# A change to a kernel

A Trainium2 kernel in raw Bass. Each change is traced through the code before it is run; then its result is given, and at the end why.

## The inputs

From the reference program:

~~~python
D_MODEL = 2048
BATCH = 1
SEQ = 256
DEPTH = 2
HEAD_DIM = 128
SB_HEADS = 6
RET_HEADS = 4
DSA_HEADS = 6
D_SB = SB_HEADS * HEAD_DIM
D_RET = RET_HEADS * HEAD_DIM
D_DSA = DSA_HEADS * HEAD_DIM
D_MIX = D_SB + D_RET + D_DSA
KV_RANK = 256
IDX_HEADS = 8
IDX_DIM = 64
IDX_SCALE = IDX_DIM ** -0.5 * IDX_HEADS ** -0.5
TOPK_MAX = 256
Q_BLOCK = 128
RET_CHUNK = 128
N_EXPERTS = 16
N_GROUPS = 4
EXPERTS_PER_GROUP = N_EXPERTS // N_GROUPS
TOP_K_EXPERTS = 2
D_FF_EXPERT = 512
LN_EPS = 1e-5
RMS_EPS = 1e-6
GN_EPS = 1e-6
DEEPNORM_ALPHA = (2 * DEPTH) ** 0.25
DEEPNORM_BETA = (8 * DEPTH) ** -0.25
SPLITS = (D_SB, D_SB, D_SB,
          D_RET, D_RET, D_RET, D_RET,
          D_DSA, KV_RANK, IDX_HEADS * IDX_DIM, IDX_DIM, IDX_HEADS)
D_IN = sum(SPLITS)
kernel_name = 'hybrid_sb_ret_dsa_grouped_moe_deepnorm'
_drawn_inputs = setup_inputs
def setup_inputs(seed: int = 0) -> dict:
    key = jax.random.key(seed)
    ks = jax.random.split(key, 16)
    f32 = jnp.float32
    nrm = lambda k, shp, sc: jax.random.normal(k, shp, f32) * sc
    return {
        'x': nrm(ks[0], (BATCH, SEQ, D_MODEL), 1.0),
        'w_in': nrm(ks[1], (DEPTH, D_MODEL, D_IN), D_MODEL ** -0.5),
        'w_kv_up': nrm(ks[2], (DEPTH, KV_RANK, DSA_HEADS * 2 * HEAD_DIM), KV_RANK ** -0.5),
        'kv_norm_g': 1.0 + nrm(ks[3], (DEPTH, KV_RANK), 0.02),
        'ret_gn_g': 1.0 + nrm(ks[4], (DEPTH, D_RET), 0.02),
        'w_o': nrm(ks[5], (DEPTH, D_MIX, D_MODEL), D_MIX ** -0.5 * DEEPNORM_BETA),
        'ln1_g': 1.0 + nrm(ks[6], (DEPTH, D_MODEL), 0.02),
        'ln1_b': nrm(ks[7], (DEPTH, D_MODEL), 0.02),
        'w_router': nrm(ks[8], (D_MODEL, N_EXPERTS), D_MODEL ** -0.5),
        'w_gate': nrm(ks[9], (DEPTH, N_EXPERTS, D_MODEL, D_FF_EXPERT), D_MODEL ** -0.5),
        'w_up': nrm(ks[10], (DEPTH, N_EXPERTS, D_MODEL, D_FF_EXPERT), D_MODEL ** -0.5),
        'w_down': nrm(ks[11], (DEPTH, N_EXPERTS, D_FF_EXPERT, D_MODEL), D_FF_EXPERT ** -0.5 * DEEPNORM_BETA),
        'ln2_g': 1.0 + nrm(ks[12], (DEPTH, D_MODEL), 0.02),
        'ln2_b': nrm(ks[13], (DEPTH, D_MODEL), 0.02),
    }
def setup_inputs(seed=0):
    import zlib
    import numpy as np
    out = dict(_drawn_inputs(seed))
    spreads = {}
    factors = {'kv_norm_g': 3.618}
    for name, (base, spread) in spreads.items():
        noise = np.random.default_rng([zlib.crc32(name.encode()), seed]).standard_normal(out[name].shape)
        drawn = base * np.exp(spread * noise) if base else spread * noise
        out[name] = __import__('jax').numpy.asarray(drawn.astype(out[name].dtype))
    for name, factor in factors.items():
        out[name] = (out[name] * factor).astype(out[name].dtype)
    return out
~~~

## The kernel

This version passes the check below. Parts that the changes do not touch are left out, as marked.

~~~python
from contextlib import ExitStack
import concourse.bass as bass
from concourse import mybir
F32 = mybir.dt.float32
I32 = mybir.dt.int32
U32 = mybir.dt.uint32
ALU = mybir.AluOpType
ACT = mybir.ActivationFunctionType
AX_X = mybir.AxisListType.X
P = 128
D_MODEL, SEQ, DEPTH = 2048, 256, 2
TILES = SEQ // P
HEAD_DIM = 128
SB_HEADS, RET_HEADS, DSA_HEADS = 6, 4, 6
KV_RANK, IDX_HEADS, IDX_DIM = 256, 8, 64
TOPK = min(256, SEQ // 4)
N_EXPERTS, N_GROUPS, D_FF = 16, 4, 512
PER_GROUP = N_EXPERTS // N_GROUPS
LN_EPS, RMS_EPS, GN_EPS = 1e-5, 1e-6, 1e-6
ALPHA = (2 * DEPTH) ** 0.25
SCALE = HEAD_DIM ** -0.5
IDX_SCALE = IDX_DIM ** -0.5 * IDX_HEADS ** -0.5
NEG = -1.0e30
TAKEN = -3.0e38
C_SBQ = 0
C_SBK = C_SBQ + SB_HEADS * HEAD_DIM
C_SBV = C_SBK + SB_HEADS * HEAD_DIM
C_RQ = C_SBV + SB_HEADS * HEAD_DIM
C_RK = C_RQ + RET_HEADS * HEAD_DIM
C_RV = C_RK + RET_HEADS * HEAD_DIM
C_RG = C_RV + RET_HEADS * HEAD_DIM
C_DQ = C_RG + RET_HEADS * HEAD_DIM
C_CKV = C_DQ + DSA_HEADS * HEAD_DIM
C_QI = C_CKV + KV_RANK
C_KI = C_QI + IDX_HEADS * IDX_DIM
C_W = C_KI + IDX_DIM
D_IN = C_W + IDX_HEADS
KT = D_MODEL // P
NW = 512
KU = 4
CHUNK_UNITS = KT // KU
RING = 8
CHUNKS = [10, 11, 9, 8, 0, 1, 2, 5, 6, 4, 7, 3]
WO_CHUNKS = D_MODEL // NW
IN_UNITS = len(CHUNKS) * CHUNK_UNITS
WO_UNITS = WO_CHUNKS * CHUNK_UNITS
EXPERT_UNITS = 3 * CHUNK_UNITS
MOE = IN_UNITS + WO_UNITS
SLOTS = P
ROWS = 2 * SEQ
COUNTS = 4 * N_EXPERTS + 2
OVER_W, OVER_X, OVER_PE, OVER_ACT, OVER_DVE, OVER_LINK = 16 * EXPERT_UNITS, 32, 10, 6, 5, 3
RT_END = 5 * D_MODEL + 8 * TILES * N_EXPERTS
PAIRS = N_EXPERTS // 2 - 1
PAIR_UNITS = 2 * EXPERT_UNITS
LAYER_UNITS = IN_UNITS + WO_UNITS + N_EXPERTS * EXPERT_UNITS
LAYER_TURNS = LAYER_UNITS // RING
FRONT_0 = MOE
FRONT_ODD = FRONT_0 + 2 * CHUNK_UNITS
BACK_EVEN = FRONT_ODD + 2 * CHUNK_UNITS
FRONT_EVEN = BACK_EVEN + CHUNK_UNITS
BACK_ODD = FRONT_EVEN + 2 * CHUNK_UNITS
LAST = PAIRS * PAIR_UNITS
BACK_LAST = BACK_EVEN + LAST + CHUNK_UNITS
TRI = 3 * P
MOST_OVERS = DEPTH * (ROWS // (SLOTS + 1))
T_ID = 0
T_SUM = T_ID + P
T_NONE = T_SUM + P
T_STRICT = T_NONE + P
T_NSTRICT = T_STRICT + P
T_CAUSAL = T_NSTRICT + P
T_DECAY = T_CAUSAL + P
T_COS = T_DECAY + RET_HEADS * TRI
T_SIN = T_COS + TILES * HEAD_DIM
T_RANK = T_SIN + TILES * HEAD_DIM
T_COLS = T_RANK + N_EXPERTS
T_SLOT = T_COLS
T_ALL = T_SLOT + SLOTS
WO_ORDER = [(n, q) for n in (0, 1) for q in (0, 3)] + [(n, q) for n in (0, 1) for q in (1, 2)]
WO_ORDER += [(n, q) for n in range(2, WO_CHUNKS) for q in (0, 3, 1, 2)]
def width(n):
    return min(NW, D_IN - n * NW)
# ... lines 84 to 97 left out
    sb = []
# ... lines 99 to 134 left out
STEPS = plan()
DRAIN = {"qiT": "act", "ckvT": "dve", "kiT": "act", "idx": "act", "kv": "act", "dqT": "dve", "log": "dve",
         "pT": "act", "out": "dve", "sbT": "act", "z": "dve", "arg": "act", "sbo": "act", "rT": "dve",
         "rs": "dve", "ro": "dve", "ryT": "dve"}
FILLS = [s for s in STEPS if s[0] in DRAIN]
FILL_AT = {s: n for n, s in enumerate(FILLS)}
BANKS = 4
def reads(kind, h):
    return {"idx": [("qiT", h // 4), ("kiT", 0)], "kv": [("ckvT", 0)], "log": [("kv", h), ("dqT", h)],
            "out": [("pT", h)], "z": [("sbT", h)], "arg": [("sbT", h)], "rs": [("rT", h)],
            "sbo": [("arg", h)], "ro": [("rs", h)]}.get(kind, [])
DRAINS = {e: sum(DRAIN[s[0]] == e for s in FILLS) for e in ("act", "dve")}
DRAIN_AT = {s: sum(DRAIN[r[0]] == DRAIN[s[0]] for r in FILLS[:n + 1]) for n, s in enumerate(FILLS)}
ACT_LINKS = 16
DVE_LINKS = 184
POOL_LINKS = 7
XT_FILLS = TILES * KT // 4
NORMS = 4
(N_CKV, N_RET, N_LN1, N_LN2) = range(NORMS)
def trunk(nc, x, w_in, w_kv_up, kv_norm_g, ret_gn_g, w_o, ln1_g, ln1_b, w_router,
          w_gate, w_up, w_down, ln2_g, ln2_b, tables, out):
    with ExitStack() as ctx:
        def sb(name, *shape):
            return ctx.enter_context(nc.sbuf_tensor(name, [P, *shape], F32))
        def sem(name):
            return ctx.enter_context(nc.semaphore(name))
        ring = sb("ring", RING, KU, NW)
        xs = sb("xs", TILES, D_MODEL)
        xT = sb("xT", KT, SEQ)
# ... lines 164 to 166 left out
        tab = sb("tab", T_COLS)
        wr = sb("wr", KT, N_EXPERTS)
        gn_col = sb("gn_col", RET_HEADS)
        kvg_col = sb("kvg_col", KV_RANK // P)
        dkv = sb("dkv", 2, 4 * P)
        dp = sb("dp", 2, TRI)
        sba = sb("sba", SB_HEADS, TRI)
        ra = sb("ra", RET_HEADS, TRI)
        sel = sb("sel", TRI)
        st = sb("st", TILES, 4, 6)
        mv = sb("mv", TILES * RET_HEADS, 2)
        var = sb("var", TILES * RET_HEADS)
        rstd = sb("rstd", TILES * RET_HEADS)
# ... lines 180 to 184 left out
        place = ctx.enter_context(nc.sbuf_tensor("place", [P, 2 * TILES], U32))
        overs = sb("overs", 1)
        counts = ctx.enter_context(nc.sbuf_tensor("counts", [P, COUNTS], I32))
# ... lines 188 to 194 left out
        ln_g, ln_b = proj[:, 0:D_MODEL], proj[:, D_MODEL:2 * D_MODEL]
# ... lines 196 to 204 left out
        pp = [ctx.enter_context(nc.psum_tensor(f"pp{i}", [P, NW], F32)) for i in range(4)]
        pb = [ctx.enter_context(nc.psum_tensor(f"pb{i}", [P, NW], F32)) for i in range(BANKS)]
        consts_in = sem("consts_in")
        x_in = sem("x_in")
        slot_in = sem("slot_in")
        hot_ready = sem("hot_ready")
        layer_in = sem("layer_in")
        lnp_in = sem("lnp_in")
        unit_in = [sem(f"unit_in{i}") for i in range(RING)]
        slots_free = sem("slots_free")
        xt_filled = sem("xt_filled")
        xt_copied = sem("xt_copied")
# ... lines 217 to 231 left out
        var_ready = sem("var_ready")
        root_ready = sem("root_ready")
        mix_added = sem("mix_added")
        x_ready = sem("x_ready")
        route_filled = sem("route_filled")
        rexp_ready = sem("rexp_ready")
        rmax_ready = sem("rmax_ready")
# ... lines 239 to 241 left out
        sorted_out = sem("sorted_out")
        xg_in = [sem(f"xg_in{i}") for i in range(2)]
        xw_filled = sem("xw_filled")
# ... lines 245 to 258 left out
        out_done = sem("out_done")
        act_link = sem("act_link")
        dve_link = sem("dve_link")
# ... lines 262 to 264 left out
        ident = tab[:, T_ID:T_ID + P]
        def freed(l, unit):
            return l * LAYER_UNITS + (RING + unit + 1)
        def wait_drained(eng, l, *steps):
            for which, semaphore in (("act", act_drained), ("dve", dve_drained)):
                at = [DRAIN_AT[s] for s in steps if DRAIN[s[0]] == which]
                if at:
                    eng.wait_ge(semaphore, l * DRAINS[which] + max(at))
        def wait_filled(eng, l, step):
            eng.wait_ge(filled, l * len(FILLS) + FILL_AT[step] + 1)
        def bank(step):
            return pb[FILL_AT[step] % BANKS]
        def wait_apart(eng, semaphore, value):
            eng.wait_ge(semaphore, value)
            eng.sem_inc(waited, 1)
        def col(c, t, n=P):
            return pr[:, t, c:c + n]
        def kvn(r):
            return cols(C_CKV + r * P)
        def cols(c):
            return pr[:, :, c:c + P]
        x_sorted = nc.dram_tensor("x_sorted", (ROWS + SLOTS, D_MODEL), F32, kind="Internal").ap()
        y_sorted = nc.dram_tensor("y_sorted", (ROWS + SLOTS, D_MODEL), F32, kind="Internal").ap()
        def window(eng, e, table):
            return eng.value_load(counts[0:1, bass.ds(e + table * N_EXPERTS, 1)], min_val=0, max_val=ROWS)
        def tokens(eng, e):
            return eng.value_load(counts[0:1, bass.ds(e + N_EXPERTS, 1)], min_val=0, max_val=SEQ)
        def overs_before(eng, e):
            return eng.value_load(counts[0:1, bass.ds(e + 3 * N_EXPERTS, 1)], min_val=0, max_val=MOST_OVERS)
        def most_tokens(eng):
            return eng.value_load(counts[0:1, COUNTS - 2:COUNTS - 1], min_val=0, max_val=SEQ)
        block = ctx.enter_context(nc.Block())
        @block.sync
        def _(sp):
            sp.sem_inc(over_x, 16)
            with sp.Fori(0, DEPTH) as l:
                g = 0
                def unit(src, dst, base, g):
                    if g % RING == 0:
                        wait_apart(sp, slots_free, base + g + 1)
                    else:
                        sp.wait_ge(slots_free, base + g + 1)
                    sp.dma_start(dst, src).then_inc(unit_in[g % RING], 16)
# ... lines 308 to 318 left out
                def front(e, u, pair):
                    for i, w in enumerate((w_gate, w_up)):
                        for q in range(CHUNK_UNITS):
                            src = w[bass.ds(l * N_EXPERTS + e, 1), q * KU * P:(q + 1) * KU * P, :]
                            unit(src.rearrange("a (k p) n -> p (a k) n", p=P), ring[:, u % RING, :, :],
                                 l * LAYER_UNITS + pair * PAIR_UNITS, u)
                            u += 1
                def back(e, u, pair):
                    for c in range(WO_CHUNKS):
                        src = w_down[bass.ds(l * N_EXPERTS + e, 1), :, c * NW:(c + 1) * NW]
                        unit(src.rearrange("a (k p) n -> p (a k) n", p=P), ring[:, u % RING, :, :],
                             l * LAYER_UNITS + pair * PAIR_UNITS, u)
                        u += 1
# ... lines 332 to 342 left out
                with sp.If(most > SLOTS):
                    wait_apart(sp, slots_free, (l + 1) * LAYER_UNITS + RING)
                    wait_apart(sp, y_out, (l + 1) * (16 * N_EXPERTS) + 32)
                    with sp.Fori(0, N_EXPERTS) as e:
                        n = tokens(sp, e)
                        with sp.If(n > SLOTS):
# ... lines 349 to 357 left out
                            for q in range(CHUNK_UNITS):
                                src = w_down[bass.ds(l * N_EXPERTS + e, 1), q * P:(q + 1) * P, :]
                                sp.dma_start(ring[:, q, :, :].rearrange("p k n -> p (k n)"),
                                             src.rearrange("a p n -> p (a n)")).then_inc(over_w, 16)
                            wait_apart(sp, over_dve, (m + 1) * OVER_DVE)
                            sp.dma_start(y_sorted[bass.ds(first, SLOTS), :], yb[0]).then_inc(over_x, 16)
                            wait_apart(sp, over_w, (m + 1) * OVER_W)
                            wait_apart(sp, over_x, (m + 1) * OVER_X + 16)
            sp.wait_ge(x_ready, 4 * DEPTH + 1)
            sp.dma_start(out.rearrange("a (t p) d -> p (a t) d", p=P), xs[:, :, :]).then_inc(out_done, 16)
            sp.wait_ge(out_done, 16)
        @block.gpsimd
        def _(pool):
            links = [0]
            pool.wait_ge(consts_in, 32)
            for table in (x_sorted, y_sorted):
                pool.dma_start(table[ROWS:ROWS + SLOTS, :], x[0, 0:SLOTS, :]).then_inc(y_out, 16)
            pool.wait_ge(y_out, 32)
            with pool.Fori(0, DEPTH) as l:
                def link(ins):
                    links[0] += 1
                    ins.then_inc(pool_link, 1)
                    pool.wait_ge(pool_link, l * POOL_LINKS + links[0])
# ... lines 381 to 388 left out
                        def table(first, n):
                            return tab[:, first:first + n].unsqueeze(1).broadcast_to([P, RET_HEADS, n])
# ... lines 391 to 407 left out
                def load(e, par):
                    first = window(pool, e, 0)
                    wait_apart(pool, xw_filled, (l * N_EXPERTS + e) * 4)
                    pool.dma_start(xg[par], x_sorted[bass.ds(first, SLOTS), :]).then_inc(xg_in[par], 16)
                def store(e, par):
                    first = window(pool, e, 0)
                    n = l * N_EXPERTS + e
                    wait_apart(pool, y_copied, n * 4 + 6)
                    wait_apart(pool, y_out, n * 16 + 32)
                    pool.dma_start(y_sorted[bass.ds(first, SLOTS), :], yb[par]).then_inc(y_out, 16)
# ... lines 418 to 430 left out
                for t in range(TILES):
                    for c in range(2):
                        pool.indirect_dma_start(
                            (xg, yb)[t][c], None, y_sorted,
                            bass.IndirectOffsetOnAxis(ap=place[:, c * TILES + t:c * TILES + t + 1], axis=0)).then_inc(
                                back_in[2 * t + c], 16)
            assert links[0] == POOL_LINKS, links
        @block.scalar
        def _(act):
            act.dma_start(tab[:, :], tables[:, 0:T_COLS]).then_inc(consts_in, 16)
            act.dma_start(wr[:, :, :], w_router.rearrange("(k p) e -> p k e", p=P)).then_inc(consts_in, 16)
            act.dma_start(xs[:, :, :], x.rearrange("a (t p) d -> p (a t) d", p=P)).then_inc(x_in, 16)
            act.sem_inc(hT_ready, 1)
            act.sem_inc(xw_copied, 1)
            links = [0]
            with act.Fori(0, DEPTH) as l:
                def link(ins):
                    links[0] += 1
                    ins.then_inc(act_link, 1)
                    act.wait_ge(act_link, l * ACT_LINKS + links[0])
                def root(which, n):
                    act.wait_ge(var_ready, l * NORMS + which + 1)
                    link(act.activation(rstd[:, 0:n], var[:, 0:n], ACT.Ln))
                    act.activation(rstd[:, 0:n], rstd[:, 0:n], ACT.Exp, scale=-0.5).then_inc(root_ready, 1)
                def copy_xT(i):
                    for f in range(XT_FILLS):
                        t, k = f // (KT // 4), f % (KT // 4) * 4
                        act.wait_ge(xt_filled, l * (2 * XT_FILLS) + (i * XT_FILLS + f + 1))
                        act.activation(xT[:, k:k + 4, t * P:(t + 1) * P],
                                       pb[f % BANKS][:, :].rearrange("p (k s) -> p k s", k=4),
                                       ACT.Copy).then_inc(xt_copied, 1)
                act.wait_ge(xt_filled, l * (2 * XT_FILLS) + 1)
                act.dma_start(kvup[:, :, :],
                              w_kv_up[bass.ds(l, 1)].rearrange("a (r p) n -> p (a r) n", p=P)).then_inc(layer_in, 16)
                act.dma_start(kvg_col[:, :],
                              kv_norm_g[bass.ds(l, 1)].rearrange("a p r -> (a p) r")).then_inc(layer_in, 16)
                act.dma_start(gn_col[:, :],
                              ret_gn_g[bass.ds(l, 1)].rearrange("a p h -> (a p) h")).then_inc(layer_in, 16)
                copy_xT(0)
                for kind, h in STEPS:
# ... lines 471 to 530 left out
                act.wait_ge(filled, (l + 1) * len(FILLS))
                act.dma_start(ln_g, ln1_g[bass.ds(l, 1)].broadcast_to([P, D_MODEL])).then_inc(lnp_in, 16)
                act.dma_start(ln_b, ln1_b[bass.ds(l, 1)].broadcast_to([P, D_MODEL])).then_inc(lnp_in, 16)
                act.dma_start(slot, tables[:, T_SLOT:T_SLOT + SLOTS]).then_inc(slot_in, 16)
                root(N_LN1, TILES)
                copy_xT(1)
                act.dma_start(ln_g, ln2_g[bass.ds(l, 1)].broadcast_to([P, D_MODEL])).then_inc(lnp_in, 16)
                act.dma_start(ln_b, ln2_b[bass.ds(l, 1)].broadcast_to([P, D_MODEL])).then_inc(lnp_in, 16)
                act.wait_ge(rmax_ready, l + 1)
                act.activation(rt[:, 1], rt[:, 0], ACT.Exp).then_inc(rexp_ready, 1)
                def copy_window(e, par):
                    for f in range(4):
                        act.wait_ge(xw_filled, (l * N_EXPERTS + e) * 4 + (f + 5))
                        act.activation(xT[:, 4 * f:4 * f + 4, par * P:(par + 1) * P],
                                       pb[3][:, :].rearrange("p (k s) -> p k s", k=4), ACT.Copy).then_inc(xw_copied, 1)
                def front(e, par, u, pair, more=True):
                    if more:
                        copy_window(e + 1, 1 - par)
                    n = l * N_EXPERTS + e
                    act.wait_ge(slots_free, l * LAYER_UNITS + pair * PAIR_UNITS + (RING + u + CHUNK_UNITS))
                    act.wait_ge(hT_filled, n + 1)
                    act.activation(sg[par], pp[2 * par][:, :], ACT.Exp, scale=-1.0).then_inc(gate_exp, 1)
                def back(e, par):
                    act.wait_ge(hT_filled, l * N_EXPERTS + e + 3)
                    act.activation(hT[par], pb[0][:, :], ACT.Copy).then_inc(hT_ready, 1)
# ... lines 556 to 584 left out
        def _(pe):
            pe.sem_inc(slots_free, RING)
            pe.sem_inc(hT_filled, 2)
            pe.sem_inc(xw_filled, 4)
            pe.wait_ge(consts_in, 32)
            pe.wait_ge(x_in, 16)
            mm = pe.matmul
            with pe.Fori(0, DEPTH) as l:
                def transpose_x(i):
                    for f in range(XT_FILLS):
                        t, k = f // (KT // 4), f % (KT // 4) * 4
                        if f >= BANKS:
                            pe.wait_ge(xt_copied, l * (2 * XT_FILLS) + (i * XT_FILLS + f - BANKS + 1))
                        for j in range(4):
                            last = pe.transpose(pb[f % BANKS][:, j * P:(j + 1) * P],
                                                xs[:, t, (k + j) * P:(k + j + 1) * P], ident)
                        last.then_inc(xt_filled, 1)
                def project_out(u):
                    n, q = WO_ORDER[u]
                    if n >= 2 and q == 0:
                        pe.wait_ge(mix_added, l * WO_CHUNKS + n - 1)
                    i = (IN_UNITS + u) % RING
                    pe.wait_ge(unit_in[i], l * (16 * LAYER_TURNS) + 16 * ((IN_UNITS + u) // RING + 1))
                    for t in range(TILES):
                        for kk in range(KU):
                            last = mm(pp[2 * (n % 2) + t][:, :], yT[:, q * KU + kk, t * P:(t + 1) * P],
                                      ring[:, i, kk, :], start=(q == 0 and kk == 0), stop=(q == 2 and kk == KU - 1))
                    last.then_inc(slots_free, 1)
                pe.wait_ge(x_ready, l * 4 + 1)
                transpose_x(0)
                pe.wait_ge(xt_copied, l * (2 * XT_FILLS) + XT_FILLS)
                for kind, h in STEPS:
                    step = (kind, h)
                    if kind in DRAIN:
                        f = FILL_AT[step]
                        wait_drained(pe, l, *FILLS[max(f - BANKS, 0):max(f - BANKS + 1, 0)], *reads(kind, h))
                        b = bank(step)
                    if kind == "proj":
# ... lines 623 to 719 left out
                    elif kind == "ro":
# ... lines 721 to 724 left out
                        mm(b[:, P:SEQ], a[:, SEQ:TRI], col(C_RV + h * P, 1), start=False,
                           stop=True).then_inc(filled, 1)
                    elif kind == "ryT":
                        pe.wait_ge(gn_ready, l + 1)
                        for j in range(4):
                            last = pe.transpose(b[:, j * P:(j + 1) * P],
                                                ro[:, j % 2, (2 * h + j // 2) * P:(2 * h + j // 2 + 1) * P], ident)
                        last.then_inc(filled, 1)
                pe.wait_ge(x_ready, l * 4 + 3)
                transpose_x(1)
                pe.wait_ge(xt_copied, (l + 1) * (2 * XT_FILLS))
                for t in range(TILES):
                    for k in range(KT):
# ... lines 738 to 749 left out
                def window_part(e, par, f):
                    n = l * N_EXPERTS + e
                    if f == 0:
                        pe.wait_ge(xg_in[par], landed(e, par))
                    pe.wait_ge(xw_copied, n * 4 + (f + 1))
                    for j in range(4):
                        k = 4 * f + j
                        last = pe.transpose(pb[3][:, j * P:(j + 1) * P], xg[par][:, k * P:(k + 1) * P], ident)
                    last.then_inc(xw_filled, 1)
                def landed(e, par):
                    if par:
                        return l * (16 * N_EXPERTS // 2) + (e - 1) * 8 + 16
                    return l * (16 * (N_EXPERTS // 2 - 1)) + e * 8
                def wait_unit(u, pair):
                    pe.wait_ge(unit_in[u % RING], l * (16 * LAYER_TURNS) + pair * (16 * PAIR_UNITS // RING)
                               + 16 * (u // RING + 1))
                def front(e, par, u, pair, more=True):
                    n = l * N_EXPERTS + e
                    pe.wait_ge(xw_copied, n * 4 + 5)
                    pe.wait_ge(h_ready, n + 1)
                    for w in range(2):
                        for q in range(CHUNK_UNITS):
                            wait_unit(u, pair)
                            for kk in range(KU):
                                k = q * KU + kk
                                last = mm(pp[2 * par + w][:, :], xT[:, k, par * P:(par + 1) * P],
                                          ring[:, u % RING, kk, :], start=(k == 0), stop=(k == KT - 1))
                            last.then_inc(slots_free, 1)
                            u += 1
                            if w == 0 and more:
                                window_part(e + 1, 1 - par, q)
                def turn(e, par):
                    n = l * N_EXPERTS + e
                    pe.wait_ge(h_ready, n + 3)
                    pe.wait_ge(hT_ready, n + 1)
                    for k in range(4):
                        last = pe.transpose(pb[0][:, k * P:(k + 1) * P], sg[par][:, k * P:(k + 1) * P], ident)
                    last.then_inc(hT_filled, 1)
                def back(e, par, u, pair):
                    n = l * N_EXPERTS + e
                    pe.wait_ge(hT_ready, n + 2)
                    for c in range(WO_CHUNKS):
                        pe.wait_ge(y_copied, n * 4 + (c + 1))
                        wait_unit(u + c, pair)
                        for k in range(KU):
                            last = mm(pb[1 + c % 2][:, :], hT[par][:, k * P:(k + 1) * P],
                                      ring[:, (u + c) % RING, k, :], start=(k == 0), stop=(k == KU - 1))
                        last.then_inc(slots_free, 1)
# ... lines 798 to 857 left out
        def _(dve):
            links = [0]
            dve.wait_ge(consts_in, 32)
            dve.wait_ge(x_in, 16)
            dve.sem_inc(h_ready, 2)
            dve.memset(overs[:, :], 0.0)
            dve.sem_inc(y_copied, 2)
            dve.sem_inc(x_ready, 1)
            with dve.Fori(0, DEPTH) as l:
                def link(ins, alone=False):
                    links[0] += 1
                    ins.then_inc(dve_link, 1)
                    if alone:
                        wait_apart(dve, dve_link, l * DVE_LINKS + links[0])
                    else:
                        dve.wait_ge(dve_link, l * DVE_LINKS + links[0])
                def ask_root(n, variance, eps):
                    dve.tensor_scalar(var[:, 0:n], variance, eps, None, ALU.add).then_inc(var_ready, 1)
                def take_root(which, n):
                    dve.wait_ge(root_ready, l * NORMS + which + 1)
                    link(dve.tensor_tensor(nt[:, 0:n], rstd[:, 0:n], rstd[:, 0:n], ALU.mult))
                    link(dve.tensor_tensor(nt[:, 0:n], nt[:, 0:n], var[:, 0:n], ALU.mult))
                    link(dve.tensor_scalar(nt[:, 0:n], nt[:, 0:n], -0.5, 1.5, ALU.mult, ALU.add))
                    link(dve.tensor_tensor(rstd[:, 0:n], rstd[:, 0:n], nt[:, 0:n], ALU.mult))
                def layer_norm(which, i):
                    for t in range(TILES):
                        link(dve.bn_aggr(mv[:, t, :], st[:, t, :, :].rearrange("p a b -> p (a b)")), alone=True)
                    ask_root(TILES, mv[:, 0:TILES, 1], LN_EPS)
                    take_root(which, TILES)
                    dve.wait_ge(lnp_in, l * 64 + 32 * (i + 1))
                    for t in range(TILES):
                        link(dve.tensor_scalar(xs[:, t, :], xs[:, t, :], mv[:, t, 0:1], rstd[:, t:t + 1],
                                               ALU.subtract, ALU.mult))
                        link(dve.tensor_tensor(xs[:, t, :], xs[:, t, :], ln_g, ALU.mult))
                        dve.tensor_tensor(xs[:, t, :], xs[:, t, :], ln_b, ALU.add).then_inc(x_ready, 1)
                for kind, h in STEPS:
                    step = (kind, h)
                    if kind == "ckvn":
# ... lines 896 to 1016 left out
                for n in range(WO_CHUNKS):
# ... lines 1018 to 1021 left out
                    last.then_inc(mix_added, 1)
                    dve.wait_ge(mix_added, l * WO_CHUNKS + n + 1)
                    for t in range(TILES):
                        link(dve.bn_stats(st[:, t, n, :], xs[:, t, n * NW:(n + 1) * NW]), alone=True)
                layer_norm(N_LN1, 0)
                dve.wait_ge(route_filled, l + 1)
                lg, pe_, c1, c2, c3, gr, m1, m2 = (rt[:, i] for i in range(8))
                link(dve.tensor_copy(lg, pb[1][:, 0:TILES * N_EXPERTS].rearrange("p (t e) -> p t e", t=TILES)))
                link(dve.tensor_reduce(nt[:, 0:TILES], lg, AX_X, ALU.max))
                dve.tensor_tensor(lg, lg, nt[:, 0:TILES].unsqueeze(2).broadcast_to([P, TILES, N_EXPERTS]),
                                  ALU.subtract).then_inc(rmax_ready, 1)
                dve.wait_ge(rexp_ready, l + 1)
                link(dve.tensor_reduce(nt[:, 0:TILES], pe_, AX_X, ALU.add))
# ... lines 1035 to 1038 left out
                def part(v, i):
                    return v[:, :, i * N_GROUPS:(i + 1) * N_GROUPS]
# ... lines 1041 to 1052 left out
                def best(value, order, mask, n, tmp):
                    def over(v):
                        return v.unsqueeze(2).broadcast_to([P, TILES, n])
                    link(dve.tensor_reduce(nt[:, 0:2], value, AX_X, ALU.max))
                    link(dve.tensor_tensor(mask, value, over(nt[:, 0:2]), ALU.is_equal))
                    link(dve.tensor_tensor(mask, mask, order, ALU.mult))
                    link(dve.tensor_reduce(nt[:, 2:4], mask, AX_X, ALU.max))
                    link(dve.tensor_tensor(mask, mask, over(nt[:, 2:4]), ALU.is_equal))
# ... lines 1061 to 1078 left out
                def part16(i):
                    return cn[:, i * N_EXPERTS:(i + 1) * N_EXPERTS]
# ... lines 1081 to 1109 left out
                link(dve.tensor_tensor(part16(0), part16(1), part16(0), ALU.subtract))
                link(dve.tensor_copy(counts[:, 3 * N_EXPERTS:4 * N_EXPERTS], part16(0)))
                dve.tensor_copy(counts[:, COUNTS - 1:COUNTS], overs[:, :]).then_inc(routed, 1)
                dve.wait_ge(xt_filled, (l + 1) * (2 * XT_FILLS))
                dve.wait_ge(sorted_out, (l + 1) * 64)
                dve.wait_ge(xw_filled, l * (4 * N_EXPERTS) + 8)
                link(dve.tensor_scalar(xs[:, :, :], xs[:, :, :], ALPHA, None, ALU.mult))
                def front(e, par, u, pair):
                    n = l * N_EXPERTS + e
                    dve.wait_ge(gate_exp, n + 1)
                    dve.tensor_scalar(sg[par], sg[par], 1.0, None, ALU.add).then_inc(moe_link, 1)
                    dve.wait_ge(moe_link, n * 3 + 1)
                    dve.reciprocal(sg[par], sg[par]).then_inc(moe_link, 1)
                    dve.wait_ge(moe_link, n * 3 + 2)
                    dve.tensor_tensor(sg[par], sg[par], pp[2 * par][:, :], ALU.mult).then_inc(moe_link, 1)
                    dve.wait_ge(moe_link, n * 3 + 3)
                    dve.wait_ge(slots_free, l * LAYER_UNITS + pair * PAIR_UNITS + (RING + u + 2 * CHUNK_UNITS))
                    dve.tensor_tensor(sg[par], sg[par], pp[2 * par + 1][:, :], ALU.mult).then_inc(h_ready, 1)
                def back(e, par, u, pair):
                    n = l * N_EXPERTS + e
                    dve.wait_ge(y_out, n * 16 + 16)
                    for c in range(4):
                        dve.wait_ge(slots_free, l * LAYER_UNITS + pair * PAIR_UNITS + (RING + u + c + 1))
                        dve.tensor_copy(yb[par][:, c * NW:(c + 1) * NW], pb[1 + c % 2][:, :]).then_inc(y_copied, 1)
                front(0, 0, FRONT_0, 0)
                with dve.Fori(0, PAIRS) as pair:
                    front(pair * 2 + 1, 1, FRONT_ODD, pair)
                    back(pair * 2, 0, BACK_EVEN, pair)
                    front(pair * 2 + 2, 0, FRONT_EVEN, pair)
# ... lines 1139 to 1143 left out
                with dve.If(most > SLOTS):
                    with dve.Fori(0, N_EXPERTS) as e:
                        many = tokens(dve, e)
                        with dve.If(many > SLOTS):
# ... lines 1148 to 1156 left out
                            for c in range(4):
                                dve.wait_ge(over_pe, m * OVER_PE + (c + 7))
                                dve.tensor_copy(yb[0][:, c * NW:(c + 1) * NW], pb[1 + c % 2][:, :]).then_inc(over_dve, 1)
                for t in range(TILES):
                    for c in range(2):
                        dve.wait_ge(back_in[2 * t + c], (l + 1) * 16)
                        link(dve.scalar_tensor_tensor(xs[:, t, :], (xg, yb)[t][c], wts[:, c, t:t + 1], xs[:, t, :],
                                                      ALU.mult, ALU.add))
                for t in range(TILES):
                    for n in range(WO_CHUNKS):
                        link(dve.bn_stats(st[:, t, n, :], xs[:, t, n * NW:(n + 1) * NW]), alone=True)
                layer_norm(N_LN2, 1)
            assert links[0] == DVE_LINKS, links
def constants():
    import numpy as np
    f = np.float32
    tab = np.zeros((P, T_ALL), f)
    p, i = np.arange(P)[:, None], np.arange(P)[None, :]
    tab[:, T_ID:T_ID + P] = p == i
    tab[:, T_SUM:T_SUM + P] = np.where(p >= i, f(-1), f(0))
    tab[:, T_NONE:T_NONE + P] = -1
    tab[:, T_STRICT:T_STRICT + P] = p < i
    tab[:, T_NSTRICT:T_NSTRICT + P] = np.where(p >= i, f(NEG), f(0))
    tab[:, T_CAUSAL:T_CAUSAL + P] = np.where(i > p, f(NEG), f(0))
    for h in range(RET_HEADS):
        log_gamma = np.log1p(-(2.0 ** (-5.0 - h)))
        for at, key, query in ((0, p, np.arange(SEQ)[None, :]), (SEQ, p + P, i + P)):
            d = query - key
            v = np.where(d >= 0, np.exp(np.maximum(d, 0) * log_gamma) * SCALE, 0.0)
            first = T_DECAY + h * TRI + at
            tab[:, first:first + v.shape[1]] = v
    theta = f(10000.0) ** (-np.linspace(0.0, 1.0, HEAD_DIM // 2, dtype=f))
    for t in range(TILES):
        ang = (np.arange(P, dtype=f) + f(t * P))[:, None] * theta[None, :]
        tab[:, T_COS + t * P:T_COS + (t + 1) * P] = np.concatenate([np.cos(ang)] * 2, 1)
        tab[:, T_SIN + t * P:T_SIN + (t + 1) * P] = np.concatenate([-np.sin(ang), np.sin(ang)], 1)
    tab[:, T_RANK:T_RANK + N_EXPERTS] = np.arange(N_EXPERTS, 0, -1)
    tab[:, T_SLOT:T_SLOT + SLOTS] = np.arange(SLOTS)
    return tab
INPUTS = ["x", "w_in", "w_kv_up", "kv_norm_g", "ret_gn_g", "w_o", "ln1_g", "ln1_b", "w_router",
          "w_gate", "w_up", "w_down", "ln2_g", "ln2_b"]
def kernel(**inputs):
    import numpy as np
    import concourse.bacc as bacc
    from concourse.bass_utils import run_bass_kernel_spmd
    nc = bacc.Bacc("TRN2", target_bir_lowering=False, num_devices=1)
    arrays, args = {}, {}
    for name in INPUTS + ["tables"]:
        a = constants() if name == "tables" else np.ascontiguousarray(inputs[name])
        if name in ("w_gate", "w_up", "w_down"):
            a = a.reshape((DEPTH * N_EXPERTS,) + a.shape[2:])
        if name in ("kv_norm_g", "ret_gn_g"):
            a = np.ascontiguousarray(a.reshape(DEPTH, -1, P).transpose(0, 2, 1))
        arrays[f"in_{name}"] = a
        args[name] = nc.dram_tensor(f"in_{name}", a.shape, F32, kind="ExternalInput").ap()
    args["out"] = nc.dram_tensor("result", (1, SEQ, D_MODEL), F32, kind="ExternalOutput").ap()
    trunk(nc, **args)
    r = run_bass_kernel_spmd(nc, [arrays], core_ids=[0])
    return r.results[0]["result"]
~~~

## The check

Each version is built for the chip and then run in the instruction-level simulator with its race detector on. The run must end, and the outputs must be finite and agree with the reference within bounds. A version can fail by a data race, a semaphore race, a deadlock, NaN or inf, wrong values, a read of memory that it has not written, or a refusal by the build. The simulator fills memory that was never written with NaN and refuses most reads of bytes that still belong to an earlier tile.

## Change 1, to the kernel above

~~~diff
--- before.py
+++ after.py
@@ -146,13 +146,13 @@
 DRAINS = {e: sum(DRAIN[s[0]] == e for s in FILLS) for e in ("act", "dve")}
 DRAIN_AT = {s: sum(DRAIN[r[0]] == DRAIN[s[0]] for r in FILLS[:n + 1]) for n, s in enumerate(FILLS)}
 ACT_LINKS = 16
-DVE_LINKS = 184
+DVE_LINKS = 164
 POOL_LINKS = 7
 XT_FILLS = TILES * KT // 4
 NORMS = 4
 (N_CKV, N_RET, N_LN1, N_LN2) = range(NORMS)
 def trunk(nc, x, w_in, w_kv_up, kv_norm_g, ret_gn_g, w_o, ln1_g, ln1_b, w_router,
-          w_gate, w_up, w_down, ln2_g, ln2_b, tables, out):
+          w_gate, w_up, w_down, in_g, in_b, ln_cols, tables, out):
     with ExitStack() as ctx:
         def sb(name, *shape):
             return ctx.enter_context(nc.sbuf_tensor(name, [P, *shape], F32))
@@ -168,6 +168,7 @@
         wr = sb("wr", KT, N_EXPERTS)
         gn_col = sb("gn_col", RET_HEADS)
         kvg_col = sb("kvg_col", KV_RANK // P)
+        ln_col = sb("ln_col", 4, KT)
         dkv = sb("dkv", 2, 4 * P)
         dp = sb("dp", 2, TRI)
         sba = sb("sba", SB_HEADS, TRI)
@@ -232,7 +233,10 @@
         var_ready = sem("var_ready")
         root_ready = sem("root_ready")
         mix_added = sem("mix_added")
-        x_ready = sem("x_ready")
+        normed = sem("normed")
+        scaled = sem("scaled")
+        ident_in = sem("ident_in")
+        cols_in = sem("cols_in")
         route_filled = sem("route_filled")
         rexp_ready = sem("rexp_ready")
         rmax_ready = sem("rmax_ready")
@@ -363,9 +367,10 @@
                             sp.dma_start(y_sorted[bass.ds(first, SLOTS), :], yb[0]).then_inc(over_x, 16)
                             wait_apart(sp, over_w, (m + 1) * OVER_W)
                             wait_apart(sp, over_x, (m + 1) * OVER_X + 16)
-            sp.wait_ge(x_ready, 4 * DEPTH + 1)
-            sp.dma_start(out.rearrange("a (t p) d -> p (a t) d", p=P), xs[:, :, :]).then_inc(out_done, 16)
-            sp.wait_ge(out_done, 16)
+            for t in range(TILES):
+                sp.wait_ge(scaled, DEPTH * 2 * TILES + t + 1)
+                sp.dma_start(out[0, t * P:(t + 1) * P, :], xs[:, t, :]).then_inc(out_done, 16)
+            sp.wait_ge(out_done, 16 * TILES)
         @block.gpsimd
         def _(pool):
             links = [0]
@@ -437,9 +442,14 @@
             assert links[0] == POOL_LINKS, links
         @block.scalar
         def _(act):
-            act.dma_start(tab[:, :], tables[:, 0:T_COLS]).then_inc(consts_in, 16)
+            act.dma_start(ident, tables[:, T_ID:T_ID + P]).then_inc(ident_in, 16)
+            for t in range(TILES):
+                act.dma_start(xs[:, t, :], x[0, t * P:(t + 1) * P, :]).then_inc(x_in, 16)
+            act.dma_start(ln_col[:, :, :], ln_cols[0]).then_inc(cols_in, 16)
+            act.dma_start(tab[:, P:T_COLS], tables[:, P:T_COLS]).then_inc(consts_in, 16)
             act.dma_start(wr[:, :, :], w_router.rearrange("(k p) e -> p k e", p=P)).then_inc(consts_in, 16)
-            act.dma_start(xs[:, :, :], x.rearrange("a (t p) d -> p (a t) d", p=P)).then_inc(x_in, 16)
+            act.dma_start(ln_g, in_g[0:1].broadcast_to([P, D_MODEL])).then_inc(lnp_in, 16)
+            act.dma_start(ln_b, in_b[0:1].broadcast_to([P, D_MODEL])).then_inc(lnp_in, 16)
             act.sem_inc(hT_ready, 1)
             act.sem_inc(xw_copied, 1)
             links = [0]
@@ -453,12 +463,15 @@
                     link(act.activation(rstd[:, 0:n], var[:, 0:n], ACT.Ln))
                     act.activation(rstd[:, 0:n], rstd[:, 0:n], ACT.Exp, scale=-0.5).then_inc(root_ready, 1)
                 def copy_xT(i):
+                    act.wait_ge(cols_in, l * 16 + 16)
                     for f in range(XT_FILLS):
                         t, k = f // (KT // 4), f % (KT // 4) * 4
                         act.wait_ge(xt_filled, l * (2 * XT_FILLS) + (i * XT_FILLS + f + 1))
-                        act.activation(xT[:, k:k + 4, t * P:(t + 1) * P],
-                                       pb[f % BANKS][:, :].rearrange("p (k s) -> p k s", k=4),
-                                       ACT.Copy).then_inc(xt_copied, 1)
+                        for j in range(4):
+                            last = act.activation(xT[:, k + j, t * P:(t + 1) * P], pb[f % BANKS][:, j * P:(j + 1) * P],
+                                                  ACT.Identity, scale=ln_col[:, 2 * i, k + j:k + j + 1],
+                                                  bias=ln_col[:, 2 * i + 1, k + j:k + j + 1])
+                        last.then_inc(xt_copied, 1)
                 act.wait_ge(xt_filled, l * (2 * XT_FILLS) + 1)
                 act.dma_start(kvup[:, :, :],
                               w_kv_up[bass.ds(l, 1)].rearrange("a (r p) n -> p (a r) n", p=P)).then_inc(layer_in, 16)
@@ -534,8 +547,12 @@
                 act.dma_start(slot, tables[:, T_SLOT:T_SLOT + SLOTS]).then_inc(slot_in, 16)
                 root(N_LN1, TILES)
                 copy_xT(1)
-                act.dma_start(ln_g, ln2_g[bass.ds(l, 1)].broadcast_to([P, D_MODEL])).then_inc(lnp_in, 16)
-                act.dma_start(ln_b, ln2_b[bass.ds(l, 1)].broadcast_to([P, D_MODEL])).then_inc(lnp_in, 16)
+                act.wait_ge(scaled, l * (2 * TILES) + 2 * TILES)
+                act.dma_start(ln_g, in_g[bass.ds(l + 1, 1)].broadcast_to([P, D_MODEL])).then_inc(lnp_in, 16)
+                act.dma_start(ln_b, in_b[bass.ds(l + 1, 1)].broadcast_to([P, D_MODEL])).then_inc(lnp_in, 16)
+                act.wait_ge(xt_copied, (l + 1) * (2 * XT_FILLS))
+                act.dma_start(ln_col[:, :, :], ln_cols[bass.ds(l + 1, 1)].rearrange("a p i k -> p (a i) k")).then_inc(
+                    cols_in, 16)
                 act.wait_ge(rmax_ready, l + 1)
                 act.activation(rt[:, 1], rt[:, 0], ACT.Exp).then_inc(rexp_ready, 1)
                 def copy_window(e, par):
@@ -586,13 +603,16 @@
             pe.sem_inc(slots_free, RING)
             pe.sem_inc(hT_filled, 2)
             pe.sem_inc(xw_filled, 4)
-            pe.wait_ge(consts_in, 32)
-            pe.wait_ge(x_in, 16)
+            pe.wait_ge(ident_in, 16)
             mm = pe.matmul
             with pe.Fori(0, DEPTH) as l:
                 def transpose_x(i):
                     for f in range(XT_FILLS):
                         t, k = f // (KT // 4), f % (KT // 4) * 4
+                        if k == 0:
+                            pe.wait_ge(normed, l * (2 * TILES) + (i * TILES + t + 1))
+                            if i == 0:
+                                pe.wait_ge(x_in, 16 * (t + 1))
                         if f >= BANKS:
                             pe.wait_ge(xt_copied, l * (2 * XT_FILLS) + (i * XT_FILLS + f - BANKS + 1))
                         for j in range(4):
@@ -610,8 +630,8 @@
                             last = mm(pp[2 * (n % 2) + t][:, :], yT[:, q * KU + kk, t * P:(t + 1) * P],
                                       ring[:, i, kk, :], start=(q == 0 and kk == 0), stop=(q == 2 and kk == KU - 1))
                     last.then_inc(slots_free, 1)
-                pe.wait_ge(x_ready, l * 4 + 1)
                 transpose_x(0)
+                pe.wait_ge(consts_in, 32)
                 pe.wait_ge(xt_copied, l * (2 * XT_FILLS) + XT_FILLS)
                 for kind, h in STEPS:
                     step = (kind, h)
@@ -730,7 +750,6 @@
                             last = pe.transpose(b[:, j * P:(j + 1) * P],
                                                 ro[:, j % 2, (2 * h + j // 2) * P:(2 * h + j // 2 + 1) * P], ident)
                         last.then_inc(filled, 1)
-                pe.wait_ge(x_ready, l * 4 + 3)
                 transpose_x(1)
                 pe.wait_ge(xt_copied, (l + 1) * (2 * XT_FILLS))
                 for t in range(TILES):
@@ -858,11 +877,11 @@
         def _(dve):
             links = [0]
             dve.wait_ge(consts_in, 32)
-            dve.wait_ge(x_in, 16)
+            dve.wait_ge(x_in, 16 * TILES)
             dve.sem_inc(h_ready, 2)
             dve.memset(overs[:, :], 0.0)
             dve.sem_inc(y_copied, 2)
-            dve.sem_inc(x_ready, 1)
+            dve.sem_inc(normed, TILES)
             with dve.Fori(0, DEPTH) as l:
                 def link(ins, alone=False):
                     links[0] += 1
@@ -879,17 +898,25 @@
                     link(dve.tensor_tensor(nt[:, 0:n], nt[:, 0:n], var[:, 0:n], ALU.mult))
                     link(dve.tensor_scalar(nt[:, 0:n], nt[:, 0:n], -0.5, 1.5, ALU.mult, ALU.add))
                     link(dve.tensor_tensor(rstd[:, 0:n], rstd[:, 0:n], nt[:, 0:n], ALU.mult))
-                def layer_norm(which, i):
+                def layer_norm(which):
                     for t in range(TILES):
-                        link(dve.bn_aggr(mv[:, t, :], st[:, t, :, :].rearrange("p a b -> p (a b)")), alone=True)
+                        last = dve.bn_aggr(mv[:, t, :], st[:, t, :, :].rearrange("p a b -> p (a b)"))
+                    link(last)
                     ask_root(TILES, mv[:, 0:TILES, 1], LN_EPS)
                     take_root(which, TILES)
-                    dve.wait_ge(lnp_in, l * 64 + 32 * (i + 1))
                     for t in range(TILES):
-                        link(dve.tensor_scalar(xs[:, t, :], xs[:, t, :], mv[:, t, 0:1], rstd[:, t:t + 1],
-                                               ALU.subtract, ALU.mult))
+                        dve.tensor_scalar(xs[:, t, :], xs[:, t, :], mv[:, t, 0:1], rstd[:, t:t + 1],
+                                          ALU.subtract, ALU.mult).then_inc(normed, 1)
+                def scale(i):
+                    dve.wait_ge(lnp_in, l * 64 + 16 * i + 32)
+                    dve.wait_ge(normed, l * (2 * TILES) + (i + TILES))
+                    for t in range(TILES):
+                        dve.wait_ge(xt_filled, l * (2 * XT_FILLS) + (i // 2 * XT_FILLS + (t + 1) * KT // 4))
                         link(dve.tensor_tensor(xs[:, t, :], xs[:, t, :], ln_g, ALU.mult))
-                        dve.tensor_tensor(xs[:, t, :], xs[:, t, :], ln_b, ALU.add).then_inc(x_ready, 1)
+                        last = dve.tensor_tensor(xs[:, t, :], xs[:, t, :], ln_b, ALU.add)
+                        last.then_inc(scaled, 1)
+                    dve.wait_ge(scaled, l * (2 * TILES) + (i + TILES))
+                scale(0)
                 for kind, h in STEPS:
                     step = (kind, h)
                     if kind == "ckvn":
@@ -1022,8 +1049,10 @@
                     last.then_inc(mix_added, 1)
                     dve.wait_ge(mix_added, l * WO_CHUNKS + n + 1)
                     for t in range(TILES):
-                        link(dve.bn_stats(st[:, t, n, :], xs[:, t, n * NW:(n + 1) * NW]), alone=True)
-                layer_norm(N_LN1, 0)
+                        last = dve.bn_stats(st[:, t, n, :], xs[:, t, n * NW:(n + 1) * NW])
+                link(last, alone=True)
+                layer_norm(N_LN1)
+                scale(TILES)
                 dve.wait_ge(route_filled, l + 1)
                 lg, pe_, c1, c2, c3, gr, m1, m2 = (rt[:, i] for i in range(8))
                 link(dve.tensor_copy(lg, pb[1][:, 0:TILES * N_EXPERTS].rearrange("p (t e) -> p t e", t=TILES)))
@@ -1110,10 +1139,6 @@
                 link(dve.tensor_tensor(part16(0), part16(1), part16(0), ALU.subtract))
                 link(dve.tensor_copy(counts[:, 3 * N_EXPERTS:4 * N_EXPERTS], part16(0)))
                 dve.tensor_copy(counts[:, COUNTS - 1:COUNTS], overs[:, :]).then_inc(routed, 1)
-                dve.wait_ge(xt_filled, (l + 1) * (2 * XT_FILLS))
-                dve.wait_ge(sorted_out, (l + 1) * 64)
-                dve.wait_ge(xw_filled, l * (4 * N_EXPERTS) + 8)
-                link(dve.tensor_scalar(xs[:, :, :], xs[:, :, :], ALPHA, None, ALU.mult))
                 def front(e, par, u, pair):
                     n = l * N_EXPERTS + e
                     dve.wait_ge(gate_exp, n + 1)
@@ -1132,6 +1157,9 @@
                         dve.wait_ge(slots_free, l * LAYER_UNITS + pair * PAIR_UNITS + (RING + u + c + 1))
                         dve.tensor_copy(yb[par][:, c * NW:(c + 1) * NW], pb[1 + c % 2][:, :]).then_inc(y_copied, 1)
                 front(0, 0, FRONT_0, 0)
+                dve.wait_ge(sorted_out, (l + 1) * 64)
+                dve.wait_ge(xw_filled, l * (4 * N_EXPERTS) + 8)
+                link(dve.tensor_scalar(xs[:, :, :], xs[:, :, :], ALPHA, None, ALU.mult))
                 with dve.Fori(0, PAIRS) as pair:
                     front(pair * 2 + 1, 1, FRONT_ODD, pair)
                     back(pair * 2, 0, BACK_EVEN, pair)
@@ -1162,11 +1190,17 @@
                         dve.wait_ge(back_in[2 * t + c], (l + 1) * 16)
                         link(dve.scalar_tensor_tensor(xs[:, t, :], (xg, yb)[t][c], wts[:, c, t:t + 1], xs[:, t, :],
                                                       ALU.mult, ALU.add))
-                for t in range(TILES):
                     for n in range(WO_CHUNKS):
-                        link(dve.bn_stats(st[:, t, n, :], xs[:, t, n * NW:(n + 1) * NW]), alone=True)
-                layer_norm(N_LN2, 1)
+                        last = dve.bn_stats(st[:, t, n, :], xs[:, t, n * NW:(n + 1) * NW])
+                link(last, alone=True)
+                layer_norm(N_LN2)
             assert links[0] == DVE_LINKS, links
+            dve.wait_ge(lnp_in, DEPTH * 64 + 32)
+            dve.wait_ge(normed, DEPTH * 2 * TILES + TILES)
+            for t in range(TILES):
+                dve.tensor_tensor(xs[:, t, :], xs[:, t, :], ln_g, ALU.mult).then_inc(dve_link, 1)
+                dve.wait_ge(dve_link, DEPTH * DVE_LINKS + t + 1)
+                dve.tensor_tensor(xs[:, t, :], xs[:, t, :], ln_b, ALU.add).then_inc(scaled, 1)
 def constants():
     import numpy as np
     f = np.float32
@@ -1194,15 +1228,24 @@
     tab[:, T_SLOT:T_SLOT + SLOTS] = np.arange(SLOTS)
     return tab
 INPUTS = ["x", "w_in", "w_kv_up", "kv_norm_g", "ret_gn_g", "w_o", "ln1_g", "ln1_b", "w_router",
-          "w_gate", "w_up", "w_down", "ln2_g", "ln2_b"]
+          "w_gate", "w_up", "w_down"]
+def norms(inputs):
+    import numpy as np
+    n = np.full((1, D_MODEL), 0, inputs["ln2_g"].dtype)
+    in_g = np.concatenate([np.ones_like(n), inputs["ln2_g"]])
+    in_b = np.concatenate([n, inputs["ln2_b"]])
+    first = [np.concatenate([inputs[k], n]) for k in ("ln1_g", "ln1_b")]
+    cols = np.stack([a.reshape(DEPTH + 1, KT, P).transpose(0, 2, 1) for a in (in_g, in_b, *first)], 2)
+    return {"in_g": in_g, "in_b": in_b, "ln_cols": np.ascontiguousarray(cols)}
 def kernel(**inputs):
     import numpy as np
     import concourse.bacc as bacc
     from concourse.bass_utils import run_bass_kernel_spmd
     nc = bacc.Bacc("TRN2", target_bir_lowering=False, num_devices=1)
     arrays, args = {}, {}
-    for name in INPUTS + ["tables"]:
-        a = constants() if name == "tables" else np.ascontiguousarray(inputs[name])
+    laid = {"tables": constants(), **norms(inputs)}
+    for name in INPUTS + list(laid):
+        a = laid[name] if name in laid else np.ascontiguousarray(inputs[name])
         if name in ("w_gate", "w_up", "w_down"):
             a = a.reshape((DEPTH * N_EXPERTS,) + a.shape[2:])
         if name in ("kv_norm_g", "ret_gn_g"):
~~~

### Trace

1. The hunks, in order.
 - Constants: `DVE_LINKS` 184 to 164; `trunk` takes `in_g, in_b, ln_cols` for ln2.
 - SBUF: `ln_col` [P, 4, 16], 256 B a partition.
 - Semaphores: `x_ready` goes; `normed`, `scaled`, `ident_in`, `cols_in` come.
 - sync: output leaves per tile on `scaled`; `out_done` 32.
 - scalar prologue: `ident`, two `xs` tiles, `ln_col`, the rest of `tab`, `wr`, `ln_g`/`ln_b`.
 - `copy_xT`: four Identity activations per bank with scale and bias from `ln_col`.
 - scalar after `copy_xT(1)`: waits, then next-layer `ln_g`, `ln_b`, `ln_col`.
 - tensor: waits on `ident_in`, `normed`, `x_in`; `consts_in` moves after `transpose_x(0)`.
 - vector: `layer_norm` split into norm and `scale`; bn links thinned; ALPHA multiply moved behind `front(0, 0, ...)`; an epilogue.
 - host: `norms`, `laid`.

2. Link count. Old `layer_norm`: 2 bn_aggr + 4 root + 4 in the tile loop, 2 of those four being tensor_scalar and 2 tensor_tensor, so 10 per call and 20 per layer. New: 1 + 4 = 5 per call, 10, plus `scale` 2 per call, 4. The two bn_stats groups go from 8 + 8 to 1 + 1, because both `link(last, alone=True)` lines stand outside their loops. ALPHA stays 1. Old 36, new 16, a difference of 20; 184 - 20 = 164. The assert holds and the waits scaled by l stay matched.

3. `normed`. Start 2, then 2 per norm: 4 and 6 in layer 0, 8 and 10 in layer 1. PE waits `l*4 + 2i + t + 1`: 1, 2; 3, 4; 5, 6; 7, 8. Each i = 1 value is met only by that tile's `tensor_scalar`. DVE's own waits are 2, 4, 6, 8, and the epilogue's `DEPTH * 2 * TILES + TILES` = 10. All exist, and all come from one engine in order.

4. `scaled`. 2 per `scale`: 2, 4, 6, 8, then 9 and 10. `scale` waits for `l*4 + i + 2`; ACT waits for 4 and 8; sync waits for 9 and 10. Each value is the right one. Tile 0 leaves for `out` while DVE works on tile 1 only, so the bytes are apart.

5. Is `x_in >= 16` on PE open to both DMAs? Two DMAs share the semaphore, and the Trainium skill's DMA page warns that such a wait can be filled by the later transfer's engines. PE however first waits for `normed >= 1`, whose first increment is `dve.sem_inc(normed, TILES)`, placed after `dve.wait_ge(x_in, 16 * TILES)`. Both transfers have reached 32 before PE gets to that wait. It cannot be passed by a mixture, so the warning does not bite.

6. Constants. `ident` has its own semaphore, waited on by PE before the loop. The rest of `tab` and `wr` give 32 on `consts_in`; vector and gpsimd wait for it, and PE does so before the STEPS loop. An ACT read of `tab` follows `xt_filled >= 1`, which follows `normed`, which follows vector's `consts_in` wait.

7. `lnp_in`. Prologue 32, +32 for ln1, +32 for the next in-norm. Waits `l*64 + 16*i + 32`: 32, 64, 96, 128, end 160; the total is 32 + 128 = 160. Can ln1's pair fill the first wait? ACT issues it after `filled` reaches the layer's end, which needs vector's drains, behind `scale(0)` in the queue. The third pair comes after `scaled >= l*4 + 4`, so it neither overwrites gains still being read nor muddles a wait.

8. In-place `xs` against PE's transposes. `scale` waits per tile for `xt_filled` at `l*16 + (i//2*8 + (t+1)*16//4)`: 4, 8; 12, 16 for l = 0; 20, 24; 28, 32 for l = 1. XT_FILLS is 8 and tile t covers fills 4t to 4t+3, so every transpose of the tile is finished. Multiply then add has a link between, and the final `scaled` wait covers both adds. Routing and `routed` come later on DVE, so a scatter gated by `routed` sees the scaled bytes.

9. Deadlock at the layer start? DVE at `scale(0)` needs fills 4 to 7; those need ACT's copies of fills 0 to 3; ACT needs `cols_in` 16 and `xt_filled`. Nothing there waits for `scaled`. At `copy_xT(1)` ACT finishes its copies before waiting for `scaled`, while DVE's `scale(TILES)` needs only fills and `lnp_in` 64, issued earlier. No cycle.

10. `ln_col`. Copies wait for `cols_in >= l*16 + 16`; layer 1's 32 comes from layer 0's reload, issued after `xt_copied >= (l+1)*16`, so the old columns are no longer read. Index l + 1 reaches 2 in a first dimension of DEPTH + 1 = 3. The stack is (3, 128, 4, 16); `"a p i k -> p (a i) k"` gives [128, 4, 16]. Order in_g, in_b, ln1_g, ln1_b matches `2 * i` and `2 * i + 1`. The last reload has no waiter, but no later access touches its bytes either. Scale and bias as [P, 1] fp32 operands on an ACTIVATE are legal by the skill's ScalarE page, and identity is a cheap filler function of the sets.

11. Algebra. PE transposes the normalised tile; gain and bias become per-partition after the transpose, so xT gets g*x+b, while `xs` gets the same by rows. Layer 0 uses ones and zeros; layer 1 uses ln2 of layer 0; the end uses row 2, ln2 of layer 1. The values agree.

12. Thinned bn waits. bn_stats write distinct `st[:, t, n, :]`, and bn_aggr starts after the last one has signalled. ScalarE/VectorE queues are strict FIFO by the skill's PSUM page, though the VectorE page says a same-engine read-after-write still needs a semaphore. Here it has one, on the last producer. `mix_added` already works so: one increment per n, then reads of both tiles. Both `mv` tiles are covered likewise before `ask_root`. The second group reads `xs[:, t]` only after the linked combine.

13. ALPHA move. `sorted_out` and `xw_filled` waits travel with it; the dropped `xt_filled` wait is given by `scale(TILES)`, which waits for `l*16 + 16`. `front(0, ...)` does not touch `xs`. The combine comes after the link. Nothing in expert 0's chain (`gate_exp`, `slots_free`) needs the ALPHA result.

14. `ln_g`/`ln_b` are `proj[:, 0:4096]` and now live into the next layer's start. Does a projection drain overwrite them before `scale(0)` has read them? If `pr` is tile-major over `proj`, chunks 10, 11, 9, 8 start at column 4096 or later, outside the range; the first overlap is chunk 0, fifth in CHUNKS. A DVE drain is in queue behind `scale(0)` and its `scaled` wait. For an ACT drain the order would come from PE waiting on DVE first, such as `ckvn`/`ckvT`; `plan` and the ACT steps are left out, so this remains open.

15. PSUM and MoE buffers at the layer turn: `transpose_x(0)` of layer 1 follows `normed` 5, after the combine of both tiles, so `pb`, `xg`, `yb` are at rest. `mv` and `rstd` readers of tile 1 precede `scale(0)`, which waits for them.

16. Weighing. Counts, order and host layout all close. The riskiest new access is `scale(0)` reading `ln_g`/`ln_b` inside `proj`; the chunk order and DVE's `dve.wait_ge(scaled, ...)` before its steps speak for it, with the ACT side unseen. No fault is established in the printed lines; the forecast is a pass, with a data race on `proj` as the remaining risk.

Verdict before the run: it passes the check (chance of passing: 82 in 100).

### Result

The version failed with a semaphore race.

~~~text
SemaphoreRace: The program ends on core 0 but no engine of the core is ordered after these semaphore increments. Wait for each on core 0 before the program ends (a plain Pool drain also waits for Pool's own DMAs):
  semaphore $138 cols_in: Activation (I-2027) (incremented it to 48)
~~~

## Trying a fix

The message says that the Activation engine raises `cols_in` ($138) to 48 and that no engine is ordered after this before the program ends. The prologue load of `ln_col` gives 16, and the reload after `copy_xT(1)` gives 32 in layer 0 and 48 in layer 1. `copy_xT` waits for `l * 16 + 16`, so only for 16 and 32. The change added that reload inside the loop, and its last run has no waiter; step 10 saw this but judged it harmless because no later access touches the bytes. A repair can supply one wait for `DEPTH * 16 + 16`. The sync engine's closing waits are printed and belong to no loop. The sibling loads need nothing: the vector epilogue waits for `lnp_in` 160, and sync for `scaled` 10 and `out_done` 32.

~~~diff
--- before.py
+++ after.py
@@ -371,4 +371,5 @@
                 sp.wait_ge(scaled, DEPTH * 2 * TILES + t + 1)
                 sp.dma_start(out[0, t * P:(t + 1) * P, :], xs[:, t, :]).then_inc(out_done, 16)
+            sp.wait_ge(cols_in, DEPTH * 16 + 16)
             sp.wait_ge(out_done, 16 * TILES)
         @block.gpsimd
~~~

The three loads total 48, so the new wait counts every increment of `cols_in`, can be met, and leaves none unordered at the end. Nothing that raises `cols_in` waits on sync after it, so no cycle arises. The message comes from the program's end, so the earlier accesses, `proj` included, probably ran clean. What remains is another check at the end or a wrong value that this stop hid; the counts and the algebra speak against both. Chance of passing: 93 in 100.

The patched version passed the check.

The run confirms the cause and the one added wait; the patched version was not run on a chip. The wait cures the fault and adds no order beyond what is missing: sync makes it after issuing both `out` stores, so the change keeps its overlaps. The reload of layer 1 still fetches a row that nothing reads. The patch changes no other wait, so no other printed place needed mending for this check.

## Why change 1 failed

The rule comes from the message: some engine of the core must be ordered after every DMA's semaphore increment before the program ends. A missing reader of the bytes does not lift that duty. The kernel before the change had neither `ln_col` nor `cols_in`, so it had no such increment to wait for. The values are not harmed, since no later access reads the last row. Whether a late increment could harm a chip is unclear; the Trainium skill's DMA page requires a DMA semaphore to be 0 at first use.

The trace in hindsight. Step 10 had the fact in hand: "The last reload has no waiter, but no later access touches its bytes either." It assumed that a wait is owed only to a later reader of the bytes, and did not ask whether the transfer must finish before the program does. Step 7 had compared final value with largest wait for `lnp_in`, finding 160 on both sides; the same comparison for `cols_in` gives 48 against 32.

Step 16's "Counts, order and host layout all close" and "No fault is established in the printed lines" were false for the same reason.

Step 5's reasoning on the shared `x_in` holds: PE gets there only after DVE has seen 32, and the patched version passes with those lines unchanged. Step 14's open question about `proj` was no fault in the simulator's run of the patched version, which leaves those lines unchanged too.

To carry over. For every DMA's semaphore increment, some engine of the core must be ordered after it before the program ends, even if nothing reads the bytes it signals. A DMA inside a loop that prefetches for the next trip is a place to look: compare its semaphore's final value with the largest wait anywhere. If the wait is smaller, find what else orders an engine after the last increment, such as a plain Pool drain for Pool's own DMAs, or add a wait.
